# A change to a kernel

A Trainium2 kernel in raw Bass. Each change is traced through the code before it is run; then its result is given, and at the end why.

## The inputs

From the reference program:

~~~python
D_MODEL = 1024
BATCH = 1
SEQ = 512
DEPTH = 2
N_MIXERS = 2
N_NSA_LAYERS = (DEPTH + 1) // 2
N_HGRN_LAYERS = DEPTH // 2
NSA_HEADS = 16
NSA_KV_GROUPS = 4
NSA_GROUP_SIZE = NSA_HEADS // NSA_KV_GROUPS
NSA_HEAD_DIM = D_MODEL // NSA_HEADS
NSA_Q_DIM = NSA_HEADS * NSA_HEAD_DIM
NSA_KV_DIM = NSA_KV_GROUPS * NSA_HEAD_DIM
NSA_IN_DIM = NSA_Q_DIM + 6 * NSA_KV_DIM + 3 * NSA_HEADS
CMP_BLOCK = 32
CMP_STRIDE = 16
SEL_BLOCK = 64
N_SELECT = 8
WINDOW = 512
Q_BLOCK = 32
FORCED_SCORE = 1.0e4
REL_BUCKETS = 32
REL_MAX_DISTANCE = 1024
HGRN_EXPAND = 128
HGRN_HEADS = D_MODEL // HGRN_EXPAND
HGRN_KEY_DIM = HGRN_EXPAND
HGRN_VALUE_DIM = D_MODEL // HGRN_HEADS
HGRN_F_DIM = HGRN_HEADS * HGRN_KEY_DIM
HGRN_IN_DIM = 2 * HGRN_F_DIM + 2 * D_MODEL
HGRN_CHUNK = 32
MOE_GROUPS = 4
MOE_EXPERTS_PER_GROUP = 4
MOE_EXPERTS = MOE_GROUPS * MOE_EXPERTS_PER_GROUP
MOE_TOP_K = 2
MOE_FF = 512
MOE_ROW_BLOCK = 128
NORM_EPS = 1e-6
HEAD_DIM = 64
D_FF = 2752
A_HEADS = 6
A_WIDTH = 384
def setup_inputs(seed=0):
    out = dict(first_inputs(seed))
    for name, value in second_inputs(seed + 1).items():
        if name != "x":
            out[name + "_2"] = value
    return out
def setup_inputs(seed=0):
    import zlib
    import numpy as np
    out = dict(_drawn_inputs(seed))
    spreads = {}
    factors = {'norm_g': 3.33,
     'nsa_q_gain': 8.0,
     'nsa_k_gain': 8.0,
     'nsa_cmp_pe': 6.578,
     'hgrn_lower_bounds': 7.655,
     'hgrn_out_gain': 6.9,
     'ffn1_norm_2': 3.292,
     'rwkv_a0_2': 2.866,
     'rwkv_k_k_2': 8.0,
     'rwkv_k_a_2': 4.81,
     'rwkv_ln_w_2': 5.805,
     'rwkv_ln_b_2': 8.0,
     'rwkv_vres_mu_2': 44.427,
     'rwkv_v0_2': 67.989,
     'dsa_kv_norm_2': 8.0,
     'ffn2_norm_2': 4.671,
     'final_norm_2': 22.117}
    for name, (base, spread) in spreads.items():
        noise = np.random.default_rng([zlib.crc32(name.encode()), seed]).standard_normal(out[name].shape)
        drawn = base * np.exp(spread * noise) if base else spread * noise
        out[name] = jnp.asarray(drawn.astype(out[name].dtype))
    for name, factor in factors.items():
        out[name] = (out[name] * factor).astype(out[name].dtype)
    return out
~~~

## The kernel

This version passes the check below. Parts that the changes do not touch are left out, as marked.

~~~python
from contextlib import ExitStack
import numpy as np
import concourse.bass as bass
from concourse import mybir
ALU = mybir.AluOpType
ACT = mybir.ActivationFunctionType
F32 = mybir.dt.float32
F32R = mybir.dt.float32r
I32 = mybir.dt.int32
AX = mybir.AxisListType.X
NEG = -1.0e30
BUCKET_STARTS = [0, 1, 2, 3, 4, 5, 6, 7, 8, 9, 10, 11, 12, 13, 14, 15, 16, 21, 27, 35, 46, 59, 77,
# ... lines 13 to 15 left out
ARENA = 26212
# ... lines 17 to 38 left out
class Signal:
# ... lines 40 to 44 left out
    def mark(self, *key):
        self.n += self.step
        if key:
            self.table[key] = self.n
        return self.sem, self.step
    def also(self, *key):
        self.table[key] = self.n
    def at(self, *key):
        return self.sem, self.table[key] if self.final else 0
# ... lines 54 to 56 left out
    def wait_ge(self, sem, value):
        if value > self.known.get(id(sem), 0):
            self.known[id(sem)] = value
            self.e.wait_ge(sem, value)
# ... lines 61 to 76 left out
    def take(self, key, *ends):
        i = self.n % len(self.bufs)
        self.n += 1
        self.place[key], self.before_it[key], self.ends[i] = i, self.ends[i], ends
        return self.bufs[i]
    def buf(self, key):
        return self.bufs[self.place.get(key, 0)]
# ... lines 84 to 88 left out
def pipeline(n, *stages):
    for t in range(n + len(stages) - 1):
        for s, f in enumerate(stages):
            if f is not None and 0 <= t - s < n:
                f(t - s)
# ... lines 94 to 99 left out
def build(nc, T, out):
    ctx = ExitStack()
    with ctx:
# ... lines 103 to 111 left out
        xT = sb("xT", [128, 8, 512])
        hflat, hflat_r = both("hT", 4096)
        hT, hTr = (x[:, :].rearrange("p (k t) -> p k t", k=8) for x in (hflat, hflat_r))
# ... lines 115 to 119 left out
        Acol = sb("Acol", [128, 4, 8])
        tiny = sb("tiny", [128, 64])
        condz = sb("condz", [128, 8, 32])[:, :, :]
        arena, arena_r = both("arena", ARENA)
# ... lines 124 to 155 left out
            def take(self, key, *ends):
                return all_banks.take((self.stage, key), *ends)
            def buf(self, key):
                return all_banks.buf((self.stage, key))
            def before(self, key):
                return all_banks.before((self.stage, key))
        def edge(eng, name):
            eng.also("edge", name)
            for other in (pe, act, dve, pool):
                if ("edge", name) in other.table:
                    eng.wait_ge(*other.at("edge", name))
        class Arena:
            def __init__(self, at=0, end=ARENA):
                self.at, self.end = at, end
            def r(self, *shape):
                return self.f(*shape, of=arena_r)
            def f(self, *shape, of=arena):
                n = int(np.prod(shape))
                assert self.at + n <= self.end, (self.at, n, self.end)
                ap = of[:, self.at:self.at + n]
                self.at += n
                if len(shape) == 2:
                    ap = ap.rearrange("p (a b) -> p a b", a=shape[0])
                if len(shape) == 3:
                    ap = ap.rearrange("p (a b c) -> p a b c", a=shape[0], b=shape[1])
                return ap
# ... lines 182 to 187 left out
        ident, ones, blk = cn("ident"), cn("ones"), cn("blk")
# ... lines 189 to 224 left out
        def cut_hi(a, c, i):
            c, i = cut_at(c, i)
            if c is None:
                return
            j, off, w = c.pieces[i]
            src, arrived = slots.buf((c.name, "job", j))
            act.wait_ge(*arrived.at(c.name, "job", j))
            hi, _ = pairs.take((c.name, i), (pe, c.name, "used", i))
            for end in pairs.before((c.name, i)):
                act.wait_ge(*end)
            a.activation(hi[:, 0:w], src[:, off:off + w], ACT.Copy).then_inc(*act.mark(c.name, "hi", i))
        def cut_lo(v, c, i):
            c, i = cut_at(c, i)
            if c is None:
                return
            j, off, w = c.pieces[i]
            src, _ = slots.buf((c.name, "job", j))
            hi, lo = pairs.buf((c.name, i))
            dve.wait_ge(*act.at(c.name, "hi", i))
            v.tensor_tensor(lo[:, 0:w], src[:, off:off + w], hi[:, 0:w].bitcast(F32), ALU.subtract) \
                .then_inc(*dve.mark(c.name, "lo", i))
        def lin3_pe(p, c, ps, pieces, name, count, rh, rl, end, kt=8, ready=None, first=0):
            for i in range(first, first + count):
                bank = ps.take((*name, i), end(i))
                for e in ps.before((*name, i)):
                    pe.wait_ge(*e)
                for k in range(kt):
                    if k % 4 == 0:
                        n = next(pieces)
                        hi, lo = pairs.buf((c.name, n))
                        pe.wait_ge(*dve.at(c.name, "lo", n))
                    if ready is not None:
                        pe.wait_ge(*ready(k))
                    cs = slice(k % 4 * 128, k % 4 * 128 + 128)
                    p.matmul(bank, hi[:, cs], rh[:, k, :], start=k == 0, stop=False, skip_group_check=True)
                    p.matmul(bank, hi[:, cs], rl[:, k, :], start=False, stop=False, skip_group_check=True)
                    t = p.matmul(bank, lo[:, cs], rh[:, k, :], start=False, stop=k == kt - 1, skip_group_check=True)
                    if k % 4 == 3 or k == kt - 1:
                        t.then_inc(*pe.mark(c.name, "used", n))
                pe.also(*name, i)
        def tok3_pe(p, c, ps, pieces, name, width, rh, rl, end, ready=None):
# ... lines 266 to 269 left out
            for k in range(8):
# ... lines 271 to 273 left out
                if ready is not None:
                    pe.wait_ge(*ready(k))
# ... lines 276 to 294 left out
        def rms_act(a, name, ps, m, dst, bias=None, split=False):
            for k in range(8):
                if k > 1:
                    act.wait_ge(*pe.at(name, "ssq", k - 2))
                a.activation(m.sq[k % 2], xT[:, k, :], ACT.Square).then_inc(*act.mark(name, "sq", k))
# ... lines 300 to 343 left out
        def norm_act(a, m, k):
# ... lines 345 to 351 left out
            a.activation(m.sq[k % 2], xT[:, k, :], ACT.Square).then_inc(*act.mark(n, "sq", k))
# ... lines 353 to 473 left out
        ar = Arena()
        Rb = ar.f(16, 512)
        pre.slices = [(arena[:, 4096 + i * SLOT:4096 + (i + 1) * SLOT], weights_in[NSLOT + i]) for i in range(4)]
        ar = Arena(20480)
# ... lines 478 to 481 left out
        pre.ps = Banks("pre")
        pre.cuts = None
        def pre_sp(s, cuts):
            s.dma_start(small[:, 0:EARLY], T["small"][:, 0:EARLY]).then_inc(*consts_in.mark("all"))
            s.dma_start(const[:, :], T["const"]).then_inc(*consts_in.mark("all"))
            s.dma_start(xT[:, :, :], T["x"]).then_inc(*x_in.mark("all"))
# ... lines 488 to 515 left out
        def pre_act(a, cuts):
# ... lines 517 to 522 left out
            for k in range(8):
                if k > 1:
                    act.wait_ge(*pe.at("pre", "ssq", k - 2))
                a.activation(pre.sq[k % 2], xT[:, k, :], ACT.Square).then_inc(*act.mark("pre", "sq", k))
            act.wait_ge(*pe.at("pre", "ssq", 7))
            a.activation(pre.rs, pre.ps.buf("ssq"), ACT.Sqrt, scale=1.0 / 1024, bias=eps).then_inc(*act.mark("pre", "root"))
# ... lines 529 to 537 left out
        def pre_dve(v, cuts, lo):
# ... lines 539 to 543 left out
            v.tensor_reduce(corners, ident[:, 0:128:32], AX, ALU.add).then_inc(*dve.mark())
# ... lines 545 to 552 left out
            for k in range(8):
                v.tensor_tensor(pre.z[:, k, :], xT[:, k, :], pre.rs, ALU.mult).then_inc(*dve.mark("pre", "z", k))
# ... lines 555 to 564 left out
            def low(k):
                dve.wait_ge(*act.at("pre", "h", k))
                dve.wait_ge(*dve.at("pre", "whole", k))
                v.tensor_tensor(lo[:, k, :], pre.tmp[k % 2], hTr[:, k, :].bitcast(F32), ALU.subtract) \
                    .then_inc(*dve.mark("pre", "lo", k))
            pipeline(8, whole, low)
# ... lines 571 to 576 left out
        ar = Arena()
        ar.at = 8192
        nsa.hl = Arena().r(8, 512)
# ... lines 580 to 586 left out
        mark = ar.at
        nsa.kcf, nsa.vcf = ar.f(1056), ar.f(1056)
        nsa.kc, nsa.vc = (x[:, 0:1024].rearrange("p (a b) -> p a b", a=2) for x in (nsa.kcf, nsa.vcf))
        nsa.flip = arena[:, ARENA - 128:ARENA]
        nsa.bt0 = arena[:, ARENA - 128 - 1024:ARENA - 128]
        nsa.raw = [[ar.f(512), ar.f(512)] for _ in range(2)]
        ar.at = mark
        nsa.b1, nsa.b2 = ar.f(2048), ar.f(2048)
        nsa.cuts = Cuts("nsa", [tiles_job(T["nsa"][i]) for i in range(4)]
                        + [tiles_job(T["nsa"][5][:, 0:1024], n=1), rows_job(T["nsa"][4], 512)])
        nsa.ps = Banks("nsa")
# ... lines 598 to 609 left out
        def nsa_proj_sp(s):
# ... lines 611 to 621 left out
            for eng in (pe, act, dve):
                sp.wait_ge(*eng.at("edge", "nsa flips"))
# ... lines 624 to 629 left out
        def nsa_proj_pe(p):
            pieces = iter(range(len(nsa.cuts.pieces)))
            lin3_pe(p, nsa.cuts, nsa.ps, pieces, ("nsa", "raw"), 4, hTr, nsa.hl, lambda i: (act, "nsa", "raw", i),
                    ready=lambda k: dve.at("pre", "lo", k))
            pre_row_pe(p)
            for i in range(12):
                lin3_pe(p, nsa.cuts, nsa.ps, pieces, ("nsa", "proj", i), 1, hTr, nsa.hl,
# ... lines 637 to 640 left out
            lin3_pe(p, nsa.cuts, nsa.ps, pieces, ("nsa", "gates"), 1, hTr, nsa.hl, lambda _: (act, "nsa", "sigmoid"))
# ... lines 642 to 645 left out
            for t4 in range(4):
                t = p.transpose(bank[:, t4 * 48:t4 * 48 + 48], nsa.raw[0][0][0:48, t4 * 128:t4 * 128 + 128],
                                ident[0:48, 0:48])
            t.then_inc(*pe.mark("nsa", "gates turned"))
            tok3_pe(p, nsa.cuts, nsa.ps, pieces, ("nsa", "v"), 512, hTr, nsa.hl, lambda t4: (dve, "nsa", "v", t4))
            for side, buf in enumerate((nsa.kcf, nsa.vcf)):
# ... lines 652 to 666 left out
                p.transpose(bank[:, 0:65], nsa.raw[0][0][0:65, 0:128], ident[0:65, 0:65]) \
# ... lines 668 to 681 left out
            edge(pe, "nsa flips")
# ... lines 683 to 691 left out
        def nsa_proj_act(a):
            c = nsa.cuts
            for i in range(4):
                cut_hi(a, c, 2 * i + 3)
                cut_hi(a, c, 2 * i + 4)
# ... lines 697 to 705 left out
            for i in range(12):
                cut_hi(a, c, 2 * i + 11)
                cut_hi(a, c, 2 * i + 12)
# ... lines 709 to 714 left out
            cut_hi(a, c, 35)
            cut_hi(a, c, 36)
# ... lines 717 to 720 left out
            for i in range(8):
                cut_hi(a, c, 37 + i)
# ... lines 723 to 737 left out
            edge(act, "nsa flips")
# ... lines 739 to 743 left out
        def nsa_proj_dve(v):
# ... lines 745 to 748 left out
            for i in range(4):
                cut_lo(v, c, 2 * i + 3)
                cut_lo(v, c, 2 * i + 4)
# ... lines 752 to 755 left out
            for i in range(12):
                cut_lo(v, c, 2 * i + 11)
                cut_lo(v, c, 2 * i + 12)
# ... lines 759 to 761 left out
            cut_lo(v, c, 35)
            cut_lo(v, c, 36)
# ... lines 764 to 766 left out
            for i in range(8):
                cut_lo(v, c, 37 + i)
# ... lines 769 to 786 left out
            edge(dve, "nsa flips")
# ... lines 788 to 791 left out
        ar.at = mark
        att = Stage("att")
        att.scores = ring([ar.f(2, 512) for _ in range(4)])
        att.turned = ring([ar.f(2, 512) for _ in range(3)])
        att.st = [ar.f(24) for _ in range(5)]
        att.diag = [ar.f(2, 128) for _ in range(2)]
        att.units = [u for tile in range(8) for u in [(tile, 0, 0)] + [(tile, b, qt) for b in (1, 2) for qt in range(4)]]
# ... lines 799 to 804 stand in the diff
        def att_gates(tile, b):
            h = att_head(tile, 0)
            return nsa.gate[:, :, h * 3 + b:h * 3 + b + 13:12]
        def att_pe(p):
            edge(pe, "att")
            extra = ada_pe(p, att.ada, late)
            def scores(u):
                tile, b, qt = att.units[u]
# ... lines 813 to 827 left out
            def turn(u):
                tile, b, qt = att.units[u]
                bank = [att.ps.take(("turned", u, half), (act, "att", "turned", u, half)) for half in range(2)]
                pb = att.scores.buf(u)
                for half in range(2):
# ... lines 833 to 835 left out
                    for k in range(4 if b == 0 else qt + 1):
                        o = bank[half][:, k * 128:k * 128 + 128]
                        if b == 0:
                            c = k * 64 + half * 32
                            t = p.transpose(o[0:31, :], pb[:, 0, c:c + 31], ident)
                        else:
                            t = p.matmul(o, pb[:, half, k * 128:k * 128 + 128], att.diag[u % 2][:, half, :], start=True,
                                         stop=True, skip_group_check=True)
                    t.then_inc(*pe.mark("att", "turned", u, half))
# ... lines 845 to 851 stand in the diff
                pe.wait_ge(*act.at("att", "turned", u, 1))
                for k in range(1 if b == 0 else qt + 1):
                    for half, rows in enumerate(halves):
                        if b == 0:
                            t = p.matmul(o[rows, :], nsa.vcmp[0:31, tile // 4, half * 64:half * 64 + 64], pt[0:31, half, :],
                                         start=True, stop=False, skip_group_check=True)
                        else:
                            off = (b - 1) * 256 + (2 * (tile // 4) + half) * 64
                            t = p.matmul(o[rows, qt * 128:qt * 128 + 128], nsa.vt[:, k, off:off + 64],
                                         pt[:, half, k * 128:k * 128 + 128], start=False, stop=b == 2 and k == qt,
                                         skip_group_check=True)
                t.then_inc(*pe.mark("att", "values", u))
# ... lines 864 to 870 stand in the diff
                tile, b, qt = att.units[u]
                pb, c = att.scores.buf(u), att.st[u % 5]
                if b == 0:
                    act.wait_ge(*dve.at("att", "top", u))
                    for i in range(8):
                        x = pb[:, 0, i * 32:i * 32 + 31]
                        a.activation(x, x, ACT.Exp, bias=c[:, i:i + 1], accum_out=c[:, 8 + i:9 + i]) \
                            .then_inc(*act.mark("att", "exp", u))
                else:
                    w = (qt + 1) * 128
                    for half in range(2):
                        act.wait_ge(*dve.at("att", "top", u, half))
                        a.activation(pb[:, half, 0:w], pb[:, half, 0:w], ACT.Exp, bias=c[:, half:half + 1],
                                     accum_out=c[:, 8 + half:9 + half]).then_inc(*act.mark("att", "exp", u))
            def turn(u):
                tile, b, qt = att.units[u]
                pt = att.turned.take(u, (pe, "att", "values", u))
                for e in att.turned.before(u):
                    act.wait_ge(*e)
                r, w = (31, 512) if b == 0 else (128, (qt + 1) * 128)
                for half in range(2):
# ... lines 892 to 901 stand in the diff
                tile, b, qt = att.units[u]
                c = att.st[u % 5]
                pb = att.scores.take(u, (pe, "att", "turned", u, 1))
# ... lines 905 to 935 left out
            def scale(u):
                tile, b, qt = att.units[u]
# ... lines 938 to 951 left out
                else:
# ... lines 953 to 956 left out
                    v.tensor_tensor(att.diag[u % 2], ident.unsqueeze(1).to_broadcast([128, 2, 128]),
                                    c[:, 16:18].unsqueeze(2).to_broadcast([128, 2, 128]), ALU.mult) \
                        .then_inc(*dve.mark("att", "scaled", u))
# ... lines 960 to 1008 stand in the diff
                cut_lo(v, m.cuts, 2 * i + 4)
                dve.wait_ge(*pe.at(m.name, "out", i))
                v.scalar_tensor_tensor(out=xT[:, i, :], in0=m.ps.buf((m.name, "out", i)), scalar=gate[:, i:i + 1],
                                       in1=xT[:, i, :], op0=ALU.mult, op1=ALU.add).then_inc(*dve.mark(m.name, "out", i))
        def moe_plan(l, resid):
# ... lines 1014 to 1019 stand in the diff
            m.rps = banks(0, 1, 2, 5, 6, 7)
            ar = Arena()
# ... lines 1022 to 1039 left out
            m.Lt = arena[:, ar.at:ar.at + 1024].rearrange("p (a b) -> p a b", a=8)
# ... lines 1041 to 1044 left out
            m.spare = arena[:, ar.at:ar.at + 512]
# ... lines 1046 to 1048 left out
            cut_r = [wbuf_r[:, 0:2048], wbuf_r[:, 2048:4096], arena_r[:, 3 * SLOT:3 * SLOT + 2048],
                     arena_r[:, 3 * SLOT + 2048:4 * SLOT]]
# ... lines 1051 to 1053 left out
            m.router = sm("router", 160 * l, 160 * l + 160).rearrange("p (k c) -> p k c", k=8)
# ... lines 1055 to 1059 left out
        def moe_sp(s, m):
# ... lines 1061 to 1065 left out
            for eng in (pe, act, dve):
                sp.wait_ge(*eng.at(n, "cuts used"))
            expert = {}
            def load(b, i):
# ... lines 1070 to 1074 left out
                src = T["moe"][bass.ds(expert[b] + 16 * m.l, 1), i, :, :].rearrange("a p c -> (a p) c")
# ... lines 1076 to 1087 left out
            pipeline(NB, None, up, down)
# ... lines 1089 to 1099 left out
        def moe_lo(v, m, piece):
# ... lines 1101 to 1104 left out
            v.tensor_tensor(lo, src[:, j * 1024:j * 1024 + 1024], hi.bitcast(F32), ALU.subtract) \
                .then_inc(*dve.mark(n, "lo", *piece))
        def route_early_pe(p, m):
            n = m.name
            for hf in range(2):
                bank = m.second.take(("shift", hf), (act, n, "shift row", hf))
                for e in m.second.before(("shift", hf)):
                    pe.wait_ge(*e)
                pe.wait_ge(*dve.at(n, "shift diagonal"))
                p.matmul(bank, ones, m.diag.rearrange("p a b -> p (a b)")[:, hf * 512:hf * 512 + 512], start=True,
                         stop=True, skip_group_check=True).then_inc(*pe.mark(n, "shift row", hf))
        def route_tile_pe(p, m, k):
            n = m.name
            if k == 0:
                m.first.take("logits", (dve, n, "logits"))
                for e in m.first.before("logits"):
                    pe.wait_ge(*e)
# ... lines 1122 to 1128 stand in the diff
        def moe_pe(p, m):
            n, ps = m.name, m.ps
            pe.also(n, "cuts used")
            bank = m.first.buf("logits")
# ... lines 1133 to 1139 left out
            def rows(t4):
                for hf in range(2):
                    bank = m.rps.take((t4, hf), (dve, n, "row", t4, hf))
# ... lines 1143 to 1149 stand in the diff
            bank = m.second.take("ranks", (dve, n, "slots"))
            for e in m.second.before("ranks"):
                pe.wait_ge(*e)
# ... lines 1153 to 1159 left out
            bank = m.first.take("index", (dve, n, "index"))
            for e in m.first.before("index"):
# ... lines 1162 to 1166 left out
            def turn_x(b):
                for hf in range(2):
# ... lines 1169 to 1172 left out
                    for k in range(4):
                        kk = hf * 4 + k
                        t = p.transpose(bank[:, k * 128:k * 128 + 128], m.xg[b % 2][:, kk * 128:kk * 128 + 128], ident)
                    t.then_inc(*pe.mark(n, "x turned", b, hf))
            def turn_a(b):
# ... lines 1178 to 1181 left out
                for k in range(4):
                    t = p.transpose(bank[:, k * 128:k * 128 + 128], m.gsb[b % 2][:, k * 128:k * 128 + 128], ident)
# ... lines 1184 to 1201 left out
            def down(b):
# ... lines 1203 to 1218 left out
                pe.also(n, "y", b)
# ... lines 1220 to 1234 left out
            for t4 in range(4):
                pe.wait_ge(*dve.at(n, "mixed", t4))
                for dt in range(8):
                    p.transpose(out[dt][:, t4 * 128:t4 * 128 + 128], m.ext[t4][:, dt * 128:dt * 128 + 128], ident) \
# ... lines 1239 to 1241 left out
        def route_early_act(a, m):
            n = m.name
            for hf in range(2):
                act.wait_ge(*pe.at(n, "shift row", hf))
                a.activation(m.shift_row[:, hf * 512:hf * 512 + 512], m.second.buf(("shift", hf)), ACT.Copy) \
                    .then_inc(*act.mark(n, "shift row", hf))
# ... lines 1248 to 1254 stand in the diff
            if k == 6:
                a.activation(m.warm, eps, ACT.Sqrt).then_inc(*act.mark())
        def route_pool(g, m):
# ... lines 1258 to 1261 left out
            pool.also(n, "sum", 1)
# ... lines 1263 to 1266 left out
        def moe_act(a, m, norm=None, cuts=None):
            n, ps = m.name, m.ps
            act.also(n, "cuts used")
            act.wait_ge(*pe.at(n, "sums"))
            a.activation(m.root, m.first.buf("logits")[:, 80:84], ACT.Sqrt, scale=1.0 / 1024, bias=eps) \
# ... lines 1272 to 1274 left out
            act.wait_ge(*dve.at(n, "second less first"))
# ... lines 1276 to 1304 left out
            for _ in range(3):
                moe_hi(a, m, next(ahead))
            for t in range(NB + 2):
                if t == 0:
                    x_hi(0)
                for i in range(len(m.steps[t])):
                    piece = next(ahead, None)
# ... lines 1312 to 1325 left out
            for i in range(3):
                cut_hi(a, cuts, i)
# ... lines 1328 to 1332 left out
        def route_early_dve(v, m):
            n = m.name
            shift = modv[:, m.j, 0:8]
            v.tensor_tensor(m.shifts, m.router, shift.unsqueeze(2).to_broadcast([128, 8, 20]), ALU.mult).then_inc(*dve.mark())
            v.tensor_tensor(m.diag, ident.unsqueeze(1).to_broadcast([128, 8, 128]),
                            shift.unsqueeze(2).to_broadcast([128, 8, 128]), ALU.mult).then_inc(*dve.mark(n, "shift diagonal"))
        def moe_dve(v, m, norm=None, cuts=None):
            n, ps = m.name, m.ps
            dve.also(n, "cuts used")
# ... lines 1342 to 1380 left out
            bank = m.first.buf("logits")
# ... lines 1382 to 1399 left out
            tt(m.ex, gl, b4(m.mx), ALU.subtract, n, "group less top")
            tt(m.d, m.m2, m.m1, ALU.subtract, n, "second less first")
# ... lines 1402 to 1410 left out
            tt(m.beg, m.end, m.nb, ALU.subtract)
# ... lines 1412 to 1434 left out
            copy(m.idx, m.first.buf("index")[:, 0:NB], n, "index")
# ... lines 1436 to 1450 left out
            def x_lo(b):
                for hf in range(2):
                    hs = slice(hf * 512, hf * 512 + 512)
                    dve.wait_ge(*act.at(n, "x hi", b, hf))
                    v.tensor_tensor(m.xl[b % 2][:, hs], ps.buf(("x", b, hf)), m.xh[b % 2][:, hs].bitcast(F32),
                                    ALU.subtract).then_inc(*dve.mark(n, "x lo", b, hf))
            def a_lo(b):
                dve.wait_ge(*act.at(n, "a hi", b))
                v.tensor_tensor(m.al[b % 2], ps.buf(("a", b)), m.ah[b % 2].bitcast(F32), ALU.subtract) \
# ... lines 1460 to 1466 left out
            for _ in range(3):
                moe_lo(v, m, next(ahead))
            for t in range(NB + 2):
                if t == 0:
                    x_lo(0)
                for i in range(len(m.steps[t])):
                    piece = next(ahead, None)
# ... lines 1474 to 1483 left out
            for i in range(3):
                cut_lo(v, cuts, i)
# ... lines 1486 to 1525 left out
        ar = Arena()
# ... lines 1527 to 1530 left out
        ar = Arena(4 * 4096)
        hg.R0, hg.rows = ar.f(2, 8, 128), ar.f(2, 8, 128)
        hg.spans = Arena(5 * 4096).r(1024)
        ar = Arena(5 * 4096 + 1024)
        hg.places = ar.f(320)
        hg.after, hg.diag1 = hg.places[:, 0:128], hg.places[:, 288:320]
# ... lines 1537 to 1541 left out
        ar = Arena(ARENA - 4096)
        hg.hi, hg.kx = [ar.r(4, 128) for _ in range(2)], [ar.f(512) for _ in range(2)]
        hg.AT, hg.ke, hg.sq, hg.St = ar.f(512), ar.f(384), ar.f(512), [ar.f(128) for _ in range(3)]
        hg.X = [hflat[:, i * 2048:i * 2048 + 2048] for i in range(2)]
        hg.cuts = Cuts("hgrn", [rows_job(T["hgrn"][i], 512) for i in range(4)]
                       + [tiles_job(T["hgrn"][4 + i]) for i in range(4)])
        hg.ps = Banks("hgrn")
# ... lines 1549 to 1553 left out
        hg.cuts.next = hg.out
# ... lines 1555 to 1593 left out
        def hg_bounds_dve(v):
            v.tensor_tensor(hg.lb, sm("hl0"), sm("hl1"), ALU.max).then_inc(*dve.mark())
            dve.chain()
            v.tensor_tensor(hg.t1, sm("hl0"), hg.lb, ALU.subtract).then_inc(*dve.mark())
            v.tensor_tensor(hg.t2, sm("hl1"), hg.lb, ALU.subtract).then_inc(*dve.mark("hgrn", "bound less top"))
# ... lines 1599 to 1607 left out
        def hg_proj_pe(p):
# ... lines 1609 to 1614 left out
            pieces = iter(range(len(hg.cuts.pieces)))
            def ready(k):
                return dve.at("hgrn", "x lo", k)
            tok3_pe(p, hg.cuts, hg.ps, pieces, ("hgrn", "f", 0), 512, hTr, hg.hl, lambda t4: (act, "hgrn", "f", 0, t4),
                    ready=ready)
# ... lines 1620 to 1726 left out
        def hg_scan_pe(p):
            def turn(h):
# ... lines 1729 to 1998 left out
        def hg_scan_dve(v):
# ... lines 2000 to 2106 left out
            for s, (t, half) in enumerate(hg.parts):
                if s > 3:
                    cut_lo(v, c, s + 3)
                if half:
                    dve.wait_ge(*pe.at("hgrn", "out", t))
                    v.scalar_tensor_tensor(out=xT[:, t, :], in0=hg.outs.buf(t), scalar=modv[:, 2, 16 + t:17 + t],
                                           in1=xT[:, t, :], op0=ALU.mult, op1=ALU.add).then_inc(*dve.mark("hgrn", "out", t))
# ... lines 2114 to 2151 left out
        def ffn_pe(p, m):
            n, nm = m.name, m.norm
            pieces = iter(range(len(m.cuts.pieces)))
# ... lines 2155 to 2163 left out
            for part, kt in enumerate(m.kt):
                if part:
                    lin3_pe(p, m.cuts, m.ps, pieces, (n, "gu", part), 2 * kt, hTr, nm.lo, emptied(part))
                lin3_pe(p, m.cuts, m.ps, pieces, (n, "down", part), 8, m.gh, m.gl, lambda i: (dve, n, "down", part, i), kt,
                        ready=lambda k: dve.at(n, "g lo", part, k))
# ... lines 2169 to 2332 left out
        def weave(*sides, beside=None, every=1):
            sides, turn = list(sides), 0
# ... lines 2335 to 2364 left out
        def mix_proj_sp(s, m):
            fetch_jobs(s, m.cuts)
            for eng in (pe, act, dve):
                sp.wait_ge(*eng.at("edge", m.name + " shift"))
            s.dma_start(m.decay, T["ret"]).then_inc(*decay_in.mark(m.name))
            s.dma_start(m.rot, T["rot"]).then_inc(*decay_in.mark(m.name))
        def mix_proj_pe(p, m):
            n, nm = m.name, m.norm
            pieces = iter(range(len(m.cuts.pieces)))
# ... lines 2374 to 2376 left out
            for s, i in enumerate(m.order):
                if i is None:
                    tok3_pe(p, m.cuts, m.ps, pieces, (n, "tok"), 264, hTr, nm.lo, lambda t4: (dve, n, "tok", t4))
                else:
                    lin3_pe(p, m.cuts, m.ps, pieces, (n, "proj"), 1, hTr, nm.lo, emptied, first=i,
                            ready=(lambda k: dve.at(nm.name, "lo", k)) if s == 0 else None)
# ... lines 2383 to 2393 left out
        def mix_proj_act(a, m):
            n, c = m.name, m.cuts
            side = index_act(a, m)
            for s in range(len(m.order) + 2):
                first, second = mix_cuts(m, s)
                for i in first:
                    cut_hi(a, c, i)
                if 0 < s <= len(m.order):
                    i = m.order[s - 1]
                    if i is None:
                        for t4 in range(4):
                            act.wait_ge(*pe.at(n, "tok"))
                            a.activation(m.rv[:, t4, :], m.ps.buf((n, "tok", t4))[:, 0:256], ACT.Identity,
                                         scale=rs_col[:, t4:t4 + 1]).then_inc(*act.mark(n, "tok", t4))
# ... lines 2408 to 2425 left out
                else:
# ... lines 2427 to 2430 left out
                    elif i is not None and i not in range(10, 25):
# ... lines 2432 to 2434 left out
                        a.activation(o[rows], x[rows], ACT.Identity, scale=keep[rows]).then_inc(*act.mark(n, "kept", i))
# ... lines 2436 to 2438 left out
        def mix_proj_dve(v, m):
# ... lines 2440 to 2471 left out
            for s in range(len(m.order) + 3):
                first, second = mix_cuts(m, s)
# ... lines 2474 to 2497 left out
        def ret_pe(p, m):
# ... lines 2499 to 2507 left out
            for j in range(9):
# ... lines 2509 to 2520 left out
                if j:
# ... lines 2522 to 2533 left out
                    t.then_inc(*pe.mark(n, "ret values", j - 1))
# ... lines 2535 to 2548 left out
        def ret_act(a, m):
            n = m.name
            def squares(i):
                act.wait_ge(*pe.at(n, "ret values", 4 * i + 3))
# ... lines 2553 to 2568 left out
        def ret_dve(v, m):
# ... lines 2570 to 2586 left out
            for j in range(8):
                i, k = m.parts[j]
                w = 512 - 128 * k
                if j > 1:
                    dve.wait_ge(*pe.at(n, "ret values", j - 2))
# ... lines 2592 to 2632 left out
        def index_act(a, m):
            n = m.name
            u = 0
            for qt in range(1, 4):
                w = (qt + 1) * 128
                for h in range(8):
# ... lines 2639 to 2644 left out
                    a.activation(m.rel[u % 2][:, 0:w], m.ps.buf(("index", qt, h))[:, 0:w], ACT.Relu,
                                 scale=0.125 * 8 ** -0.5).then_inc(*act.mark(n, "relu", qt, h))
# ... lines 2647 to 2688 left out
        def dsa_pe(p, m):
# ... lines 2690 to 2713 left out
            def turn(u):
# ... lines 2715 to 2723 left out
            def values(u):
                h, qt = m.units[u]
                if qt == 0:
                    m.ops.take(("olat", h), (act, n, "olat", h))
                    for e in m.ops.before(("olat", h)):
                        pe.wait_ge(*e)
                pe.wait_ge(*act.at(n, "dsa turned", u))
                pt = m.PT.buf(u)
                for k in range(qt + 1):
                    t = p.matmul(m.ops.buf(("olat", h))[:, qt * 128:qt * 128 + 128], m.ctok[:, k, :], pt[:, k * 128:k * 128 + 128],
                                 start=k == 0, stop=k == qt, skip_group_check=True)
                t.then_inc(*pe.mark(n, "dsa values", u))
# ... lines 2736 to 2748 left out
        def dsa_act(a, m):
            n, ps = m.name, m.dps
            def latents(u):
                h, qt = m.units[u]
                j = (h + 1) // 2
                if u == 0 or qt == 0 and h in (1, 3):
                    act.wait_ge(*pe.at(n, "ql", j))
                    for g in (2 * j, 2 * j + 1):
                        if g > 3:
                            act.wait_ge(*pe.at(n, "dsa", 4 * g - 13))
                        a.activation(m.qls[g % 4], ps.buf(("ql", g)), ACT.Copy, scale=0.125).then_inc(*act.mark(n, "ql", g))
            def exps(u):
# ... lines 2761 to 2766 left out
            def turn(u):
# ... lines 2768 to 2773 left out
            def values(u):
                h, qt = m.units[u]
                if qt == 3:
                    act.wait_ge(*pe.at(n, "dsa values", u))
                    if h > 1:
                        act.wait_ge(*pe.at(n, "dsa out", h // 2 - 1))
                    a.activation(m.olat[h % 2], m.ops.buf(("olat", h)), ACT.Copy).then_inc(*act.mark(n, "olat", h))
# ... lines 2781 to 2787 left out
        def dsa_dve(v, m):
# ... lines 2789 to 2800 left out
            def scale(u):
# ... lines 2802 to 2812 left out
            def take(key, *end):
                bank = ps.take(key, *end)
                for e in ps.before(key):
                    pe.wait_ge(*e)
                return bank
# ... lines 2818 to 2866 left out
        def rwkv_in_act(a, m):
# ... lines 2868 to 2911 left out
            a.activation(m.E1, m.cum, ACT.Exp, scale=-rate).then_inc(*act.mark(n, "E1"))
            a.activation(m.bh, m.cum, ACT.Exp, scale=rate).then_inc(*act.mark(n, "E2"))
            act.wait_ge(*dve.at(n, "less"))
            a.activation(m.ah, m.ah, ACT.Exp, scale=-rate).then_inc(*act.mark(n, "E3"))
# ... lines 2916 to 2925 left out
        def rwkv_in_dve(v, m):
# ... lines 2927 to 2931 left out
            if l == 0:
# ... lines 2933 to 2937 left out
                for half in (up, down):
                    v.tensor_copy(us[half, down], ident[half, half]).then_inc(*dve.mark())
# ... lines 2940 to 3000 left out
            def take(what, end):
                bank = [m.cps.take((what, i, r), end(r)) for r in range(2)]
                for r in range(2):
                    for e in m.cps.before((what, i, r)):
                        pe.wait_ge(*e)
                return bank
# ... lines 3007 to 3129 left out
            def take(key, *end):
                bank = ps.take(key, *end)
                for e in ps.before(key):
                    pe.wait_ge(*e)
                return bank
# ... lines 3135 to 3227 left out
        def out_part_pe(p, m, s):
# ... lines 3229 to 3245 left out
            if ks[0] == 3:
                pe.also(c.name, "out", i)
        def o_hi(a, m, k, *events):
            for e in events:
                act.wait_ge(*e)
            a.activation(m.hi[k], hT[:, k, :], ACT.Copy).then_inc(*act.mark(m.name, "o hi", k))
        def o_lo(v, m, k):
            dve.wait_ge(*act.at(m.name, "o hi", k))
            v.tensor_tensor(m.rest[k], hT[:, k, :], m.hi[k].bitcast(F32), ALU.subtract).then_inc(*dve.mark(m.name, "o lo", k))
        def mix_out_pe(p, m):
            n = m.name
            edge(pe, n + " rwkv norm")
# ... lines 3258 to 3280 left out
        def mix_out_act(a, m):
            n, c = m.name, m.out
            edge(act, n + " rwkv norm")
            cut_hi(a, c, 0)
# ... lines 3285 to 3289 left out
            cut_hi(a, c, 1)
            cut_hi(a, c, 2)
            act.wait_ge(*pe.at(n, "y sums"))
            a.activation(m.kcol, m.ps.buf("y sums")[:, 0:24], ACT.Sqrt, scale=1.0 / 64, bias=geps) \
                .then_inc(*act.mark(n, "deviation"))
            cut_hi(a, c, 3)
# ... lines 3296 to 3299 left out
            for s in (4, 5, 6):
                cut_hi(a, c, s)
            for k in range(3):
                o_hi(a, m, k, dve.at(n, "y out", k))
            for s in range(4, 16):
                cut_hi(a, c, s + 3)
# ... lines 3306 to 3308 left out
        def mix_out_dve(v, m):
            n, l, c = m.name, m.l, m.out
            edge(dve, n + " rwkv norm")
# ... lines 3312 to 3316 left out
            cut_lo(v, c, 0)
            for k in range(4, 8):
                o_lo(v, m, k)
            cut_lo(v, c, 1)
            cut_lo(v, c, 2)
            dve.wait_ge(*act.at(n, "deviation"))
            v.reciprocal(m.kcol, m.kcol).then_inc(*dve.mark(n, "y factor"))
            cut_lo(v, c, 3)
            o_lo(v, m, 3)
            for i in range(3):
# ... lines 3327 to 3334 left out
                v.tensor_tensor(hT[:, i, :], y, m.g[:, i, :], ALU.mult).then_inc(*dve.mark(n, "y out", i))
                cut_lo(v, c, 4 + i)
# ... lines 3337 to 3339 left out
            for s in range(4, 16):
                cut_lo(v, c, s + 3)
                j, ks, t = PARTS[s]
                i = 4 * j + t
                if ks[0] == 3:
# ... lines 3345 to 3347 left out
                    v.tensor_tensor(xT[:, i, :], m.ps.buf(("out", i)), xT[:, i, :], ALU.add).then_inc(*dve.mark(c.name, "out", i))
            norm_dve(v, m.after, 7)
        def mix_pe(p, m):
            mix_proj_pe(p, m)
            weave(rwkv_in_pe(p, m), ret_pe(p, m))
            edge(pe, m.name + " heads")
            dsa = dsa_pe(p, m)
            weave(*[head_pe(p, m, i) for i in range(3)], beside=dsa, every=2)
            edge(pe, m.name + " chunks")
            weave(chunks_pe(p, m), dsa)
            mix_out_pe(p, m)
        def mix_act(a, m):
            mix_proj_act(a, m)
            weave(rwkv_in_act(a, m), ret_act(a, m))
            edge(act, m.name + " heads")
            dsa = dsa_act(a, m)
            next(dsa)
            weave(*[head_act(a, m, i) for i in range(3)], beside=dsa, every=2)
            edge(act, m.name + " chunks")
            weave(chunks_act(a, m), dsa)
            mix_out_act(a, m)
        def mix_dve(v, m):
            mix_proj_dve(v, m)
            weave(rwkv_in_dve(v, m), ret_dve(v, m))
            edge(dve, m.name + " heads")
            dsa = dsa_dve(v, m)
            next(dsa)
            weave(*[head_dve(v, m, i) for i in range(3)], beside=dsa, every=2)
            edge(dve, m.name + " chunks")
            weave(chunks_dve(v, m), dsa)
            mix_out_dve(v, m)
        def mix_out_sp(s, m, c):
            for j, name in enumerate((" chunks", " rwkv norm")):
                for eng in (pe, act, dve):
                    sp.wait_ge(*eng.at("edge", m.name + name))
                fetch_job(s, c, j)
        fin = Stage("fin")
        fin.o = Arena(8192).f(8, 512)
        fin.norm = Norm("fin norm", None, lambda k: dve.at("ffn11", "down", 2, k))
        fin.ps = Banks("fin")
# ... lines 3388 to 3393 left out
        def fin_dve(v):
            norm_col_dve(v, fin.norm)
            dve.wait_ge(*act.at("fin norm", "row"))
            for k in range(8):
                v.scalar_tensor_tensor(out=fin.o[:, k, :], in0=xT[:, k, :], scalar=sm("finn")[:, k:k + 1], in1=rs_row,
# ... lines 3399 to 3404 left out
        nsa_res = res_plan("nsa out", [T["nsa_out"][i] for i in range(2)], banks(0, 1, 2, 5, 6, 7))
# ... lines 3406 to 3412 left out
        for l in range(2):
            ffns[l][0].cuts.next = mixes[l].cuts
            mixes[l].out.next, mixes[l].after = ffns[l][1].cuts, ffns[l][1].norm
        ffns[0][1].cuts.next = ffns[1][0].cuts
        def sync_program(s):
# ... lines 3418 to 3421 left out
            fetch_jobs(s, nsa_res.cuts)
# ... lines 3423 to 3431 left out
        def tensor_program(p):
# ... lines 3433 to 3435 left out
            res_pe(p, nsa_res, moes[0])
# ... lines 3437 to 3443 left out
                mix_pe(p, m)
                ffn_pe(p, ffns[l][1])
            fin_pe(p)
# ... lines 3447 to 3453 stand in the diff
            hg_scan_act(a)
            moe_act(a, moes[1], ffns[0][0].norm, ffns[0][0].cuts)
            for l in range(2):
# ... lines 3457 to 3459 left out
                ffn_act(a, ffns[l][1], afters[l][1])
            fin_act(a)
# ... lines 3462 to 3468 stand in the diff
            hg_scan_dve(v)
            moe_dve(v, moes[1], ffns[0][0].norm, ffns[0][0].cuts)
# ... lines 3471 to 3539 left out
def constants():
# ... lines 3541 to 3543 left out
    c["ident"] = np.eye(128, dtype=f)
# ... lines 3545 to 3588 left out
def lay_out(a):
# ... lines 3590 to 3619 left out
    out["moe"] = np.concatenate([m1, m3, m2], axis=1)
# ... lines 3621 to 3631 left out
    for l in range(2):
# ... lines 3633 to 3635 left out
        extra = a["rwkv_vres_w_in_2"][0] if l else np.zeros((1024, 16), f)
        wa = np.concatenate([w[:, 0:1280], w[:, b:b + 1024], ik, ik, w[:, c:c + 512], w[:, c + 768:c + 1024],
                             _pad(extra, 128 * 3)], axis=1)
# ... lines 3639 to 3654 left out
    s["router"] = np.concatenate([_rows(np.concatenate([a["moe_router_group"][l], a["moe_router_expert"][l]],
# ... lines 3656 to 3674 left out
def kernel(**inputs):
# ... lines 3676 to 3680 left out
    T = {k[3:]: nc.dram_tensor(k, v.shape, mybir.dt.from_np(v.dtype), kind="ExternalInput").ap()
# ... lines 3682 to 3687 left out
~~~

## The check

Each version is built for the chip and then run in the instruction-level simulator with its race detector on. The run must end, and the outputs must be finite and agree with the reference within bounds. A version can fail by a data race, a semaphore race, a deadlock, NaN or inf, wrong values, a read of memory that it has not written, or a refusal by the build. The simulator fills memory that was never written with NaN and refuses most reads of bytes that still belong to an earlier tile. The race detector takes semaphore waits and drains, with what follows from them, as order. Queue order serves between TensorE's matmuls and transposes, except in the row-tile case below; on another engine it does not order a compute instruction's write after an earlier compute instruction's read, whatever the distance. It also counts as data races, when nothing orders them, two engines on one PSUM bank and 32-partition quadrant, reads included; two matmuls from different row tiles of one tiling mode into one bank and quadrant; and two Pool instructions in which different Q7 cores both read or both write the same 16 partitions, the cores being counted from each operand's start partition. A wait on an engine's compute instruction covers its earlier compute instructions. Most reads of SBUF or PSUM bytes last written under another tensor's name are refused, padding included.

## Change 1, to the kernel above

~~~diff
--- before.py
+++ after.py
@@ -799,6 +799,7 @@
         att.ps = banks(0, 1, 2, 3, 4, 5)
         att.ada = banks(6)
         att.out = banks(7)
+        att.lo = arena_r[:, 8192:12288].rearrange("p (k t) -> p k t", k=8)
         halves = (slice(0, 64), slice(64, 128))
         def att_head(tile, half):
             return 4 * (2 * (tile // 4) + half) + tile % 4
@@ -845,7 +846,7 @@
             def values(u):
                 tile, b, qt = att.units[u]
                 if b == 0:
-                    att.out.take(tile, (dve, "att", "out", tile))
+                    att.out.take(tile, (dve, "att", "o lo", tile))
                     for e in att.out.before(tile):
                         pe.wait_ge(*e)
                 o, pt = att.out.buf(tile), att.turned.buf(u)
@@ -864,7 +865,7 @@
             pipeline(len(att.units), scores, None, None, turn, None, values, lambda u: next(extra, None))
             for _ in extra:
                 pass
-        def att_act(a):
+        def att_act(a, cuts):
             edge(act, "att")
             extra = ada_act(a, att.ada, late)
             def exps(u):
@@ -892,10 +893,17 @@
                     act.wait_ge(*pe.at("att", "turned", u, half))
                     a.activation(pt[0:r, half, 0:w], att.ps.buf(("turned", u, half))[0:r, 0:w], ACT.Copy) \
                         .then_inc(*act.mark("att", "turned", u, half))
-            pipeline(len(att.units), None, exps, None, None, turn, None, lambda u: next(extra, None))
+            def values(u):
+                tile, b, qt = att.units[u]
+                if b == 2 and qt == 3:
+                    act.wait_ge(*pe.at("att", "values", u))
+                    a.activation(hTr[:, tile, :], att.out.buf(tile), ACT.Copy).then_inc(*act.mark("att", "o hi", tile))
+                if tile == 7 and b == 2 and qt < 3:
+                    cut_hi(a, cuts, qt)
+            pipeline(len(att.units), None, exps, None, None, turn, values, lambda u: next(extra, None))
             for _ in extra:
                 pass
-        def att_dve(v):
+        def att_dve(v, cuts):
             edge(dve, "att")
             extra = ada_dve(v, att.ada, late)
             def bias(u):
@@ -960,49 +968,43 @@
             def values(u):
                 tile, b, qt = att.units[u]
                 if b == 2 and qt == 3:
-                    dve.wait_ge(*pe.at("att", "values", u))
-                    v.tensor_copy(hT[:, tile, :], att.out.buf(tile)).then_inc(*dve.mark("att", "out", tile))
+                    dve.wait_ge(*act.at("att", "o hi", tile))
+                    v.tensor_tensor(att.lo[:, tile, :], att.out.buf(tile), hT[:, tile, :], ALU.subtract) \
+                        .then_inc(*dve.mark("att", "o lo", tile))
+                if tile == 7 and b == 2 and qt < 3:
+                    cut_lo(v, cuts, qt)
             pipeline(len(att.units), None, bias, scale, None, None, values, lambda u: next(extra, None))
             for _ in extra:
                 pass
         def res_plan(name, srcs, resid_bank):
             m = Stage(name)
-            ar = Arena(4096)
-            m.hi, m.lo = ar.r(8, 512), ar.r(8, 512)
+            m.hi, m.lo = hTr, att.lo
             m.cuts = Cuts(name, [tiles_job(x) for x in srcs])
             m.ps = resid_bank
             return m
         def res_pe(p, m, moe):
-            edge(pe, m.name)
-            route_early_pe(p, moe)
-            pe.wait_ge(*dve.at(m.name, "o lo", 7))
+            pe.also("edge", m.name)
             pieces = iter(range(16))
             for i in range(8):
-                lin3_pe(p, m.cuts, m.ps, pieces, (m.name, "out"), 1, m.hi, m.lo, lambda i: (dve, m.name, "out", i), first=i)
-                if i:
+                lin3_pe(p, m.cuts, m.ps, pieces, (m.name, "out"), 1, m.hi, m.lo, lambda i: (dve, m.name, "out", i), first=i,
+                        ready=(lambda k: dve.at("att", "o lo", k)) if i == 0 else None)
+                if i == 0:
+                    for eng in (act, dve):
+                        pe.wait_ge(*eng.at("edge", m.name))
+                    route_early_pe(p, moe)
+                else:
                     route_tile_pe(p, moe, i - 1)
             route_tile_pe(p, moe, 7)
         def res_act(a, m, moe):
             edge(act, m.name)
-            for i in range(3):
-                cut_hi(a, m.cuts, i)
-            for k in range(8):
-                a.activation(m.hi[:, k, :], hT[:, k, :], ACT.Copy).then_inc(*act.mark(m.name, "o hi", k))
-            route_early_act(a, moe)
             for i in range(8):
                 cut_hi(a, m.cuts, 2 * i + 3)
                 cut_hi(a, m.cuts, 2 * i + 4)
                 if i == 0:
-                    act.wait_ge(*dve.at(m.name, "o lo", 7))
+                    route_early_act(a, moe)
                 route_tile_act(a, moe, i)
         def res_dve(v, m, gate, moe):
             edge(dve, m.name)
-            for i in range(3):
-                cut_lo(v, m.cuts, i)
-            for k in range(8):
-                dve.wait_ge(*act.at(m.name, "o hi", k))
-                v.tensor_tensor(m.lo[:, k, :], hT[:, k, :], m.hi[:, k, :].bitcast(F32), ALU.subtract) \
-                    .then_inc(*dve.mark(m.name, "o lo", k))
             route_early_dve(v, moe)
             for i in range(8):
                 cut_lo(v, m.cuts, 2 * i + 3)
@@ -1014,6 +1016,7 @@
             m = Stage(f"moe{l}")
             ar = Arena(5 * 4096)
             m.resid = resid
+            m.h = hT if l else arena[:, 4096:8192].rearrange("p (k t) -> p k t", k=8)
             m.sq, m.acc, m.shifts = [ar.f(512), ar.f(512)], ar.f(512), ar.f(8, 20)
             m.diag, m.shift_row = ar.f(8, 128), ar.f(1024)
             m.first, m.second = banks(3), banks(4)
@@ -1122,7 +1125,7 @@
             bank = m.first.buf("logits")
             pe.wait_ge(*act.at(n, "h", k))
             for t4 in range(4):
-                t = p.matmul(bank[:, t4 * 20:t4 * 20 + 20], hT[:, k, t4 * 128:t4 * 128 + 128], m.router[:, k, :],
+                t = p.matmul(bank[:, t4 * 20:t4 * 20 + 20], m.h[:, k, t4 * 128:t4 * 128 + 128], m.router[:, k, :],
                              start=k == 0 and t4 == 0, stop=k == 7, skip_group_check=True)
             p.matmul(bank[:, 84:104], ones, m.shifts[:, k, :], start=False, stop=k == 7, skip_group_check=True) \
                 .then_inc(*pe.mark(n, "logits", k))
@@ -1143,7 +1146,7 @@
                     for e in m.rps.before((t4, hf)):
                         pe.wait_ge(*e)
                     for k in range(4):
-                        t = p.transpose(bank[:, k * 128:k * 128 + 128], hT[:, hf * 4 + k, t4 * 128:t4 * 128 + 128], ident)
+                        t = p.transpose(bank[:, k * 128:k * 128 + 128], m.h[:, hf * 4 + k, t4 * 128:t4 * 128 + 128], ident)
                     t.then_inc(*pe.mark(n, "row", t4, hf))
             for t4 in range(3):
                 rows(t4)
@@ -1248,7 +1251,7 @@
         def route_tile_act(a, m, k):
             n = m.name
             act.wait_ge(*m.resid(k))
-            a.activation(hT[:, k, :], xT[:, k, :], ACT.Identity, scale=Acol[:, m.j, k:k + 1]).then_inc(*act.mark(n, "h", k))
+            a.activation(m.h[:, k, :], xT[:, k, :], ACT.Identity, scale=Acol[:, m.j, k:k + 1]).then_inc(*act.mark(n, "h", k))
             if k > 1:
                 act.wait_ge(*pool.at(n, "sum", k - 2))
             a.activation(m.sq[k % 2], xT[:, k, :], ACT.Square).then_inc(*act.mark(n, "sq", k))
@@ -3447,7 +3450,7 @@
         def scalar_program(a):
             pre_act(a, nsa.cuts)
             nsa_proj_act(a)
-            att_act(a)
+            att_act(a, nsa_res.cuts)
             res_act(a, nsa_res, moes[0])
             moe_act(a, moes[0], cuts=hg.cuts)
             hg_proj_act(a)
@@ -3462,7 +3465,7 @@
         def vector_program(v):
             pre_dve(v, nsa.cuts, nsa.hl)
             nsa_proj_dve(v)
-            att_dve(v)
+            att_dve(v, nsa_res.cuts)
             res_dve(v, nsa_res, modv[:, 0, 16:24], moes[0])
             moe_dve(v, moes[0], cuts=hg.cuts)
             hg_proj_dve(v)
~~~

### Trace

1. The hunks, in order.
- `att.lo` is a new view `arena_r[:, 8192:12288]`, 8 × 512.
- `att.out` (bank 7) is now released by `(dve, "att", "o lo", tile)`.
- `att_act` and `att_dve` take `cuts`. ACT gains a `values` stage that writes `hTr[:, tile, :]`, plus cuts 0 to 2. DVE writes `att.lo` instead of copying to `hT`, and also makes cuts 0 to 2.
- `res_plan` takes `hTr` and `att.lo` as `m.hi` and `m.lo`.
- `res_pe` replaces its opening edge by a mark, starts the first product, then waits for ACT and DVE and runs `route_early_pe`. `res_act` and `res_dve` lose the split.
- `moe_plan` adds `m.h`: arena 4096:8192 for l = 0, `hT` for l = 1. The logits, the row transposes and the ACT write use it.
- The two programs pass `nsa_res.cuts`.

2. Bank 7: could ACT, DVE and PE meet there? For a tile, the last unit (b = 2, qt = 3) marks `pe "values" u`. ACT does `act.wait_ge(*pe.at("att", "values", u))`, reads the bank and marks `"o hi"`. DVE does `dve.wait_ge(*act.at("att", "o hi", tile))`, reads it and marks `"o lo"`. PE at the next tile's b = 0 waits on `att.out.before(tile)`, which is now that `"o lo"` mark. For tile 0 the order comes from `edge(pe, "att")`; after tile 7, residual bank 7 waits on `"o lo", 7`. The three accesses form one chain. The DVE subtract has one PSUM input and one SBUF input, which the Trainium skill's PSUM page allows.

3. Operand `hT[:, tile, :]` in the subtract: who wrote it? ACT wrote `hTr[:, tile, :]` just before. Both views come from `both("hT", 4096)`, whose body is left out. The older lines use `hTr[...].bitcast(F32)`, so could the plain view carry another tensor's name? Both are returned by one call with one name, "hT", and their dtypes have equal width. The printed lines give no second name, so the read sees the rounded high part and low = value − high.

4. `att.lo` at 8192:12288: what lives there during attention? `ar.at = 8192` starts the nsa buffers, and lines 580 to 586, which allocate them, are left out. The span is exactly 8 × 512, the size of sixteen 64-wide query heads in eight tiles. If it holds the queries by tile, tile k's slot is written only after `pe "values"` of tile k's last unit. PE matmuls complete in program order, as the Trainium skill's TensorE page states, so scores of tile k are done by then; scores running ahead (six units, at tile k + 1) read another slot. The allocation itself cannot be confirmed from the printed lines.

5. `hTr` written by ACT in attention: are earlier readers finished? The old DVE copy wrote the same tiles at the same point. ACT now passes `edge(act, "att")`, which waits for PE's and DVE's marks, so the projection matmuls that read `hTr` are done.

6. Early cuts: does `cut_hi(a, cuts, qt)` at tile 7, qt 0 to 2, match `cut_lo`? Units b = 2, qt = 0, 1, 2 give pieces 0, 1, 2 once each on both engines. ACT waits for the job's arrival and for the pair's `pe used`; DVE waits for `act "hi"`. The loop then takes 3, 4, then 5, 6, up to 17, 18, so no piece is repeated or skipped. A stall would need the residual weights' DMA to wait on something after this point. Its slot logic and lines 3418 to 3421 are left out.

7. `res_pe` without its opening edge: is each operand of the first product ready? For i = 0, `ready` waits on `dve "o lo" k`, k = 0 to 7; each follows `act "o hi"`, so `hTr[:, k, :]` and `att.lo[:, k, :]` have both landed. Pieces 0 and 1 wait on `dve "lo"`. Later products run after these waits on the same queue.

8. Could the new order deadlock? PE's edge mark is `also`, the count at the end of attention, so ACT and DVE pass their edges. DVE runs `route_early_dve`, which marks `"shift diagonal"`. PE finishes product 0, waits for the two edges, and issues shift row 0; shift row 1 waits on bank 4 for `act "shift row" 0`. ACT first does cuts 3 and 4. With as few as three pairs these need `used` 0 and 1, both marked in product 0. ACT then reads row 0 and PE continues. Product 1 needs piece 3's low part, which DVE makes after `route_early_dve`. No cycle appears.

9. ACT lost `act.wait_ge(*dve.at(m.name, "o lo", 7))`. Its purpose was to keep `route_tile_act` off `hT` while DVE read it. Now ACT writes `m.h`, arena 4096:8192, so PE can go on reading `hTr` through product 7. The write follows `edge(act, m.name)`, with PE's and DVE's attention work complete, so the former contents are dead. The old `m.hi` occupied this same span after the same edge. `m.lo` starts at 8192, so there is no overlap; `m.sq`, `m.diag` and the rest start at 20480.

10. `m.h` beyond the residual: `route_tile_pe` waits `act "h" k` before the read, and covers k = 0 to 7. `rows` in `moe_pe` reads it later, after `pe.also(n, "cuts used")`. Could an expert load land on 4096:8192 first? SP waits for "cuts used", which does not cover `rows`. But the source is `bass.ds(expert[b] + ...)`, so the load needs the routed expert, which is computed from the `"ranks"` product. Rows 0 to 2 precede ranks and index on PE, and matmuls complete in order. Where row 3 is issued, and where the slots and moe buffers lie, is in lines left out. This is the open risk, without a printed line that shows a conflict.

11. The removed name `("att", "out")` has no printed reader left. For l = 1, `m.h` is `hT`, so that layer is as before.

12. Forecast: waits, banks, cuts and edges close in the printed lines. The riskiest new access is `m.h` read by `rows` inside arena 4096:8192, held by the expert loads' dependence on the ranks that PE produces after rows 0 to 2; next is `att.lo` over the nsa buffers, held by the `"values"` wait. No printed line leads to a fault, so a pass is expected, with those hidden layouts as the doubt.

Verdict before the run: it passes the check (chance of passing: 68 in 100).

### Result

The version read memory that it had not written, or went out of bounds.

~~~text
RuntimeError: Attempt to read data for sbuf tensor hT (id: 9) accessed memory that's potentially conflicting with
  - hT_r (line 104, 
~~~

## Trying a fix

The message, cut after `(line 104, `, refuses a read under the name hT (id: 9) because its bytes conflict with hT_r. The id and line number both belong to that message. `both("hT", 4096)` hands out two views, `hT` and `hTr`. The change makes `att_act` write `hTr[:, tile, :]` as the high part, and DVE, after waiting for that `"o hi"` mark, subtracts `hT[:, tile, :]`. The wait orders the accesses, but the bytes were last written as hT_r, so the plain operand in `att_dve` sets off the refusal. A repair must read the high part under the writer's name, as FP32. `hTr[...].bitcast(F32)` does so, as `low(k)` in `pre_dve` already does. Writing through `hT` instead would break the matmuls' `m.hi`. Among the printed changed lines, no other read has this slip: `m.h` is written and read through one view, and `att.lo` stays `arena_r`.

~~~diff
--- before.py
+++ after.py
@@ -970,5 +970,5 @@
                 if b == 2 and qt == 3:
                     dve.wait_ge(*act.at("att", "o hi", tile))
-                    v.tensor_tensor(att.lo[:, tile, :], att.out.buf(tile), hT[:, tile, :], ALU.subtract) \
+                    v.tensor_tensor(att.lo[:, tile, :], att.out.buf(tile), hTr[:, tile, :].bitcast(F32), ALU.subtract) \
                         .then_inc(*dve.mark("att", "o lo", tile))
                 if tile == 7 and b == 2 and qt < 3:
~~~

The subtract now reads the bytes under hT_r, the name ACT wrote them with, and the cast keeps shape and width, so the refusal should go. Waits, banks and space totals are unchanged. What the first fault may have hidden is the placement of `att.lo` over the attention buffers, and `m.h` in arena 4096:8192 against expert loads or a left-out reader that still names `hT`. The printed waits support both placements, so a pass is more likely than not. Chance of passing: 77 in 100.

The patched version passed the check.

The pass confirms that the subtract's operand name was what the check refused, and that no further fault stops this version; it was not run on a chip. The patch adds no wait and gives up no overlap and no part of the change. The instruction reads the same bytes at the same point as before, so the patch quiets the name rule and does not alter the program's data.

## Why change 1 failed

The deciding rule comes from the check's description: most reads of SBUF or PSUM bytes last written under another tensor's name are refused. A wait orders the two instructions but does not change the owning name. By the code a chip would get the same bytes in the same order either way. The older kernel wrote by `v.tensor_copy(hT[:, tile, :], ...)` and read back as `hT`, so writer and reader shared a name.

The trace in hindsight. Step 3 went wrong. It asked the right question, then closed it with "Both are returned by one call with one name, "hT"" and "The printed lines give no second name". The body of `both` was not needed to doubt this: the call returns two handles, and the check judges by name.

The printed code showed the pattern. `cut_lo` uses `hi[:, 0:w].bitcast(F32)`, and the removed `res_dve` lines used `m.hi[:, k, :].bitcast(F32)`, each after a printed write through the same F32R handle. Step 3 cited this habit and then dismissed it; the new subtract was the exception.

Step 4's size is right, but that the span holds the queries was a guess about unprinted contents, as the step itself allowed. The patched version keeps that layout and passes, which clears the placement without showing what the span holds. Step 12's "No printed line leads to a fault" is false, and its doubt went to hidden layouts instead. The order found in step 2 was right but answers a different question from ownership.

To carry over. When a change moves a write to another handle over the same bytes, such as from `hT` to `hTr`, check that each following read uses the writing handle, with a bitcast if the dtype must differ; a correct semaphore wait does not satisfy the checker's name rule.
